# A change to a kernel

A Trainium2 kernel in raw Bass. Each change is traced through the code before it is run; then its result is given, and at the end why.

## The inputs

From the reference program:

~~~python
D_MODEL = 1024
BATCH = 1
SEQ = 256
DEPTH = 2
CTX_LEN = 256
GRID_W = 64
EPS = 1e-6
SSM_WIDTH = 512
SSM_GROUP = 16
SSM_GROUPS = SSM_WIDTH // SSM_GROUP
SSM_STATE = 64
DT_MIN = 0.001
DT_MAX = 0.1
RET_WIDTH = 512
RET_HEADS = 4
RET_HEAD_DIM = RET_WIDTH // RET_HEADS
RET_CHUNK = 128
ROPE_BASE = 10000.0
PEER_HEADS = 8
PEER_NKEYS = 128
PEER_EXPERTS = PEER_NKEYS * PEER_NKEYS
PEER_DKEY = 128
PEER_TOPK = 16
PEER_BLOCK = 128
IN_COLS = SSM_WIDTH + 4 * RET_WIDTH + 2 * D_MODEL
IN_SPLITS = (SSM_WIDTH, SSM_WIDTH + RET_WIDTH, SSM_WIDTH + 2 * RET_WIDTH,
             SSM_WIDTH + 3 * RET_WIDTH, SSM_WIDTH + 4 * RET_WIDTH,
             SSM_WIDTH + 4 * RET_WIDTH + D_MODEL)
kernel_name = "hybrid_s5_retention_peer_diffusion_trunk"
~~~

The reference program's inputs, by name, type and shape:

~~~text
x: float32 [1, 256, 1024]
c: float32 [1, 1024]
ctx: float32 [1, 256, 1024]
c_ctx: float32 [1024]
w_mod: float32 [2, 1024, 6144]
b_mod: float32 [2, 6144]
norm1_g: float32 [2, 1024]
norm2_g: float32 [2, 1024]
w_in: float32 [2, 1024, 4608]
ssm_B_re: float32 [2, 32, 64, 16]
ssm_B_im: float32 [2, 32, 64, 16]
ssm_C_re: float32 [2, 32, 16, 64]
ssm_C_im: float32 [2, 32, 16, 64]
ssm_D: float32 [2, 512]
ssm_lam_re_f: float32 [2, 32, 64]
ssm_lam_im_f: float32 [2, 32, 64]
ssm_log_dt_f: float32 [2, 32]
ssm_lam_re_b: float32 [2, 32, 64]
ssm_lam_im_b: float32 [2, 32, 64]
ssm_log_dt_b: float32 [2, 32]
w_ssm_glu: float32 [2, 512, 2048]
ret_decay_f: float32 [2, 4]
ret_decay_b: float32 [2, 4]
w_ret_up: float32 [2, 512, 1024]
w_out: float32 [2, 1024, 1024]
peer_w_q: float32 [2, 1024, 1024]
peer_sub_keys: float32 [2, 8, 2, 128, 64]
peer_u: float32 [2, 16384, 1024]
peer_v: float32 [2, 16384, 1024]
final_norm_g: float32 [1024]
~~~

## The kernel

This version passes the check below. Parts that the changes do not touch are left out, as marked.

~~~python
import math
from contextlib import ExitStack
import concourse.bass as bass
import numpy as np
from concourse import mybir
P = 128
DM = 1024
KD = DM // P
CTX, SEQ = 256, 256
TL = CTX + SEQ
DEPTH = 2
SSM = 512
# ... lines 13 to 15 left out
GRID_W = 64
EPS = 1e-6
NH, NK, TOPK = 8, 128, 16
CANDS = TOPK + (TOPK - 1) * TOPK // 2
HALF = 64
RING = 4
SLOT = 2048
MOD_UNITS = 24
# ... lines 24 to 26 left out
MERGE_UNITS, OUT_UNITS, WQ_UNITS = 8, 4, 4
# ... lines 28 to 37 left out
C_N = 693
# ... lines 39 to 50 left out
LANES = DEPTH * NG
B_FRE, B_FIM, B_BRE, B_BIM, B_RE, B_IM, B_CRE, B_CIM = range(8)
STAGES = [("mod", 0, 0)]
for _l in range(DEPTH):
# ... lines 55 to 74 stand in the diff
        out[st] = base
        base += units_of(st)
    return out
BASE = first_units()
# ... lines 79 to 93 stand in the diff
    return [s for s in STAGES if s[0] in ("norm1", "norm2", "final")].index(st)
class Chain:
    def __init__(self, eng, sem):
        self.eng, self.sem, self.n, self.extra = eng, sem, 0, None
    def value(self):
        return self.n if self.extra is None else self.extra + self.n
    def link(self, ins):
        self.mark(ins)
        self.eng.wait_ge(self.sem, self.value())
# ... lines 103 to 105 left out
    def loop(self, i, per):
        self.start, self.per, self.extra = self.n, per, i * per
    def end(self, turns):
        assert self.n - self.start == self.per, (self.n - self.start, self.per)
        self.n, self.extra = self.start + turns * self.per, None
def build_program(nc, a, until=None):
    stages = STAGES if until is None else STAGES[:until]
    ctx = ExitStack()
    with ctx:
        def sb(name, shape, dt=F32, on=ctx):
            return on.enter_context(nc.sbuf_tensor(name, shape, dt))
        def sem(name):
            return ctx.enter_context(nc.semaphore(name))
        lend = ExitStack()
        xT = sb("xT", [P, KD, TL], on=lend)
        lend.close()
        lend = ExitStack()
        hot = sb("hot", [P, 4, 2, 4, P], on=lend)
        lend.close()
        ehi = sb("ehi", [P, 4, DM], F32R)
        cst = sb("cst", [P, C_N])
# ... lines 127 to 129 left out
        modT = sb("modT", [P, DEPTH, 6, KD, 2])
# ... lines 131 to 135 left out
        zeros = sb("zeros", [P, P])
# ... lines 137 to 188 left out
        first = ExitStack()
# ... lines 190 to 192 left out
        first = ExitStack()
# ... lines 194 to 197 left out
        wlB = sb("wlB", [P, 2, 256], F32R, on=first)
        first.close()
        sb("first_space", [P, KD * 2 * 384 + 3 * 384], on=peer)
        over = ExitStack()
        gateB = sb("gateB", [P, NK, 256], on=over)
        over.close()
        h2n = sb("h2n", [P, DM], on=peer)
# ... lines 205 to 210 stand in the diff
        ga = sb("ga", [P, NK], on=over)
# ... lines 212 to 218 stand in the diff
        rs2 = sb("rs2", [P, 256], on=over)
        h2T = sb("h2T", [P, KD, 256], on=over)
        mrow1 = sb("mrow1", [P, 6 * DM], on=over)
        qrT = sb("qrT", [P, NH, 256], on=over)
        keys = sb("keys", [P, NH, 256], on=over)
        sc = sb("sc", [P, 2, NH * 2, NK], on=over)
        sc2 = sb("sc2", [P, 4, NK], on=over)
# ... lines 226 to 240 left out
        over = ExitStack()
        yout = sb("yout", [P, 3, DM], on=over)
        over.close()
        over = ExitStack()
# ... lines 245 to 247 left out
        ps = ctx.enter_context(nc.psum_tensor("ps", [P, 8, 512], F32))
# ... lines 249 to 253 left out
        x_low_back, x_half_back, x_back = sem("x_low_back"), sem("x_half_back"), sem("x_back")
# ... lines 255 to 276 left out
        gates_on, sg_ready, m_ready, x_ready = sem("gates_on"), sem("sg_ready"), sem("m_ready"), sem("x_ready")
# ... lines 278 to 281 left out
        hot_ready, gate_ps, gate_ready = sem("hot_ready"), sem("gate_ps"), sem("gate_ready")
        uhi_ready, ulo_ready, vhi_ready, vlo_ready = sem("uhi_ready"), sem("ulo_ready"), sem("vhi_ready"), sem("vlo_ready")
        a_ready, act_ready, w_ready, y_ready, y_col = (
# ... lines 285 to 290 stand in the diff
        ident = cst[:, C_ID:C_ID + P]
        iota = cst[:, C_IOTA:C_IOTA + P]
        eps = cst[:, C_EPS:C_EPS + 1]
# ... lines 294 to 297 left out
        def arrived(eng, u, i=None, per=0):
            n = 16 * (u // RING + 1)
            eng.wait_ge(unit_in[u % RING], n if i is None else i * (16 * per // RING) + n)
        def unit_used(eng, u, i=None, per=0):
            n = u // RING + 1
            eng.wait_ge(used[u % RING], n if i is None else i * (per // RING) + n)
# ... lines 304 to 306 left out
        def count(eng, s, n):
            eng.wait_ge(s, n + CREDIT[s.name])
# ... lines 309 to 314 left out
        def gather_arrived(eng, slot, i):
            eng.wait_ge(gather_in[slot % 2], i * 32 + 16 * (slot // 2 + 1))
        block = ctx.enter_context(nc.Block())
        @block.sync
        def _(sp):
            sp.dma_start(cst[:, :], a["consts"]).then_inc(const_in, 16)
            sp.dma_start(par[:, :], a["params"]).then_inc(const_in, 16)
            sp.dma_start(xT[:, :, :], a["x_t"]).then_inc(const_in, 16)
            def load(u, src, i=None, per=0):
                n = u // RING
                if i is None:
                    if n >= 1:
                        sp.wait_ge(used[u % RING], n)
                else:
                    sp.wait_ge(used[u % RING], i * (per // RING) + n)
                w = src.shape[-1]
                sp.dma_start(ring[:, u % RING, 0:w], src).then_inc(unit_in[u % RING], 16)
            def stream(u, src, count):
                head = RING if u < RING else 0
                for k in range(head):
                    load(u + k, src[k])
                turns_ = (count - head) // RING
                with sp.Fori(0, turns_) as i:
                    for k in range(RING):
                        load(u + head + k, src[bass.ds(i * RING + (head + k), 1)].rearrange("o p n -> (o p) n"), i, RING)
            for st in stages:
# ... lines 341 to 344 left out
                elif kind == "front":
                    for k in range(FRONT_UNITS):
                        load(u + k, a["w_front"][l, k])
                    sp.wait_ge(h_ready, KD * (norms_before(("norm1", l, 0)) + 1))
                    sp.dma_start(mcst[:, :], a["mixer_consts"]).then_inc(mcst_in, 16)
                elif kind == "s5":
                    def taps(i):
                        n = 4 * l + i
                        sp.wait_ge(kbar_ready, n + 1)
                        scratch = a["k_scratch"][n]
                        sp.dma_start(scratch, kbar[:, :, :]).then_inc(k_out, 16)
                        sp.wait_ge(k_out, 16 * (n + 1))
                        for b in range(T8):
                            src = scratch.rearrange("(j r) g x -> r g j x", j=4)[0:16, :, :, 16 * b:16 * b + P]
                            dst = mk[16 * b:16 * b + 16, :, :].rearrange("p (g j) x -> p g j x", g=2)
                            sp.dma_start(dst, src).then_inc(m_in, 16)
# ... lines 361 to 374 left out
                elif kind == "merge":
                    stream(u, a["w_merge"][l], MERGE_UNITS)
                    stream(u + MERGE_UNITS, a["w_out"][l], OUT_UNITS)
                elif kind == "route":
                    stream(u, a["w_q"][l], WQ_UNITS)
                    if h == 1:
                        sp.wait_ge(h_ready, KD * (norms_before(("norm2", l, h)) + 1))
                        sp.dma_start(keys[:, :, :], a["keys"][l]).then_inc(keys_in, 16)
# ... lines 383 to 391 stand in the diff
                    sp.wait_ge(stored, 16)
        @block.gpsimd
        def _(pool):
            for st in stages:
                kind, l, h = st
                if kind == "route":
                    p = passes_before(st)
                    if p + 1 == routes_by(l):
                        pool.wait_ge(h_ready, KD * (norms_before(("norm2", l, h)) + 1))
                        pool.dma_start(a["x_scratch"], xT[:, :, :]).then_inc(x_held, 16)
                    for tb in range(2):
                        pool.wait_ge(eq_ready, 2 * p + tb + 1)
                        e4 = eq[:, tb, 0, :, :].rearrange("p (h k) a -> p h k a", h=NH)
                        t4 = topf[:, tb, 0::2, :].unsqueeze(2).to_broadcast([P, NH, TOPK, TOPK])
                        pool.tensor_tensor(e4, e4, t4, ALU.mult).then_inc(eq_times, 1)
                elif kind == "experts":
# ... lines 408 to 427 stand in the diff
            def mm(out, w, x, start, stop, **k):
                return pe.matmul(out, w, x, start=start, stop=stop, **k)
            def norm_mean(st, sqb, w):
                n = norms_before(st)
                for k in range(KD):
                    pe.wait_ge(sq_ready, KD * n + k + 1)
                    last = mm(ps[:, 7, 0:w], cst[:, C_ONES_D:C_ONES_D + P], sqb[:, k, :], k == 0, k == KD - 1)
# ... lines 435 to 453 left out
            for st in stages:
# ... lines 455 to 489 left out
                elif kind == "s5":
                    lo, hi = layer_width(l)
                    w_ = hi - lo
# ... lines 493 to 634 left out
                elif kind == "merge":
                    lo, hi = layer_width(l)
                    w_ = hi - lo
                    pe.wait_ge(ys_ready, 4 * (l + 1))
                    pe.wait_ge(yr_ready, l + 1)
                    for j in range(MERGE_UNITS):
# ... lines 641 to 644 left out
                        for part in range(3):
                            src = gT if part == 2 else uT
# ... lines 647 to 651 left out
                    for j in range(OUT_UNITS):
                        v = u + MERGE_UNITS + j
                        arrived(pe, v)
                        if j >= 2:
                            pe.wait_ge(x_ready, X_COUNT[st] + j - 1)
# ... lines 657 to 662 left out
                elif kind == "route":
                    p = passes_before(st)
                    def queries(k):
                        arrived(pe, u + k)
                        if k >= 2:
                            pe.wait_ge(qr_ready, WQ_UNITS * p + k - 1)
# ... lines 669 to 676 left out
                    def scores(k):
                        pe.wait_ge(qr_ready, WQ_UNITS * p + k + 1)
                        if k >= 2:
                            pe.wait_ge(score_ready, WQ_UNITS * p + k - 1)
# ... lines 681 to 691 left out
                    pe.wait_ge(score_ready, WQ_UNITS * (p + 1))
# ... lines 693 to 698 left out
                    for tb in range(2 if h else 1):
                        for k in range(3):
                            last = pe.transpose(ps[:, tb, k * P:(k + 1) * P], pick[:, tb, k, :], ident)
                    if not h:
                        for c in range(KD):
# ... lines 704 to 727 stand in the diff
                        hi, lo_ = ehi[:, k % 2, :], elo[:, v % RING, 0:DM]
                        for c in range(KD):
                            s_ = slice(c * P, (c + 1) * P)
                            if l:
                                mm(ps[:, 4 + k % 4, :], hi[:, s_], h2[:, c, :, :].rearrange("p s t -> p (s t)"), c == 0, False)
                                last = mm(ps[:, 4 + k % 4, 0:256], lo_[:, s_], h2[:, c, 0, :], False, c == KD - 1)
                            else:
                                o = ps[:, 6 + k % 2, 0:384]
                                mm(o, hi[:, s_], h2[:, c, 0, :], c == 0, False)
                                mm(o, hi[:, s_], h2[:, c, 1, :], False, False)
                                last = mm(o, lo_[:, s_], h2[:, c, 0, :], False, c == KD - 1)
                        last.then_inc(a_ready, 1)
                    def down(k, i):
                        v = u + k
                        pe.wait_ge(vlo_ready, i * RING + (ub + k + 1))
                        count(pe, w_ready, i * RING + (ub + k + 1))
                        hi, lo_ = ehi[:, 2 + k % 2, :], elo[:, v % RING, DM:2 * DM]
                        for tb in range(tiles):
                            t_ = slice(tb * P, (tb + 1) * P)
                            for w_, val in ((wh, hi), (wh, lo_), (wl, hi)):
                                for n in range(2):
                                    last = mm(ps[:, 2 * tb + n, :], w_[:, k % 2, t_], val[:, n * 512:(n + 1) * 512],
# ... lines 750 to 781 stand in the diff
            act.wait_ge(const_in, 48)
            def squares(st, sqb, lo, w):
                for k in range(KD):
                    act.activation(sqb[:, k, :], xT[:, k, lo:lo + w], ACT.Square).then_inc(sq_ready, 1)
# ... lines 786 to 789 left out
            def shifted(st, dst, w, lo, row):
                n = norms_before(st)
                for k in range(KD):
                    act.wait_ge(h_scaled, KD * n + k + 1)
                    for hf in range(w // 256):
                        side = hf if w > 256 else lo // CTX
# ... lines 796 to 802 left out
            def mod_rows(u, row, first, n, bank):
                with act.Fori(0, n // RING) as i:
                    for k in range(RING):
                        unit_used(act, u + k, i, RING)
                        act.activation(row[:, bass.ds(i * (256 * RING) + 256 * (first + k), 256)],
                                       ps[:, bank + k, 0:256], ACT.Copy).then_inc(mod_row, 1)
            for st in stages:
                kind, l, h = st
                u = BASE[st]
                if kind == "mod":
# ... lines 813 to 821 left out
                    act.activation(sp_(S_COS), sp_(S_T2), ACT.Sin, scale=-1.0,
                                   bias=cst[:, C_HPI:C_HPI + 1]).then_inc(s5_trig, 1)
                    stddev(("norm1", 0, 0), rs1, TL)
                    mod_rows(u, mrow0, 0, MOD_UNITS, 0)
                elif kind == "norm1":
                    if l:
                        act.wait_ge(x_ready, X_COUNT[st])
                        act.wait_ge(x_back, 16 * passes_done(st))
# ... lines 830 to 832 left out
                elif kind == "norm2" or kind == "final":
                    act.wait_ge(x_ready, X_COUNT[st])
                    if passes_done(st):
                        act.wait_ge(x_back, 16 * passes_done(st))
# ... lines 837 to 840 left out
                elif kind == "front":
# ... lines 842 to 847 left out
                    for k in range(FRONT_UNITS):
                        unit_used(act, u + k)
                        b = 2 * (k % 2)
                        if k < 4:
                            src = ps[:, b:b + 2, :].rearrange("p b (t c) -> p (b t) c", c=256)
                            if k < 2:
                                dst = unat[:, 16 * k:16 * k + 16, :, :].rearrange("p g r c -> p r g c")
                                src = src.rearrange("p r (g c) -> p r g c", c=16)
                            else:
                                dst = vN[:, :, (k - 2) * 256:(k - 1) * 256]
                        else:
                            dst, src = kT[:, 2 * k - 8:2 * k - 6, :], ps[:, b:b + 2, :]
                        act.activation(dst, src, ACT.Copy).then_inc(proj_out, 1)
                elif kind == "s5":
                    lo, hi = layer_width(l)
                    w_ = hi - lo
# ... lines 864 to 912 left out
                    for i in range(S5_ITER):
                        ahead = i + 1 < S5_ITER
# ... lines 915 to 929 left out
                elif kind == "ret":
# ... lines 931 to 939 left out
                    for hd in range(RH):
                        act.wait_ge(o_ps, l * RH + hd + 1)
                        act.activation(oT[:, hd, lo:hi], ps[:, 6 + hd % 2, lo:hi], ACT.Copy).then_inc(o_copied, 1)
# ... lines 943 to 948 left out
                elif kind == "merge":
                    lo, hi = layer_width(l)
                    w_ = hi - lo
                    act.wait_ge(yr_ready, l + 1)
                    for j in range(MERGE_UNITS):
# ... lines 954 to 956 left out
                        act.activation(sgb[:, j % 2, 0:w_], ps[:, 2 + j % 2, 0:w_], ACT.Sigmoid).then_inc(sg_ready, 1)
                elif kind == "route":
                    p = passes_before(st)
                    def scores_out(k):
                        act.wait_ge(score_out, WQ_UNITS * p + k + 1)
                        b = 2 + 2 * (k % 2)
                        act.activation(sc[:, :, 4 * k:4 * k + 4, :].rearrange("p t a n -> p t (a n)"), ps[:, b:b + 2, :],
                                       ACT.Copy).then_inc(score_ready, 1)
                    for k in range(WQ_UNITS):
                        unit_used(act, u + k)
                        act.activation(qrT[:, 2 * k:2 * k + 2, :],
                                       ps[:, k % 2, :].rearrange("p (a b) -> p a b", a=2), ACT.Copy).then_inc(qr_ready, 1)
# ... lines 969 to 978 left out
                    idxT = peer_tiles(l)[1]
                    if h:
                        act.activation(idxT[:, :, 0:256].rearrange("p k (b t) -> p b k t", b=2),
                                       ps[:, 0:2, 0:3 * P].rearrange("p b (k t) -> p b k t", k=3), ACT.Copy
                                       ).then_inc(pick_col, 1)
                    else:
                        act.activation(h2n[:, :], ps[:, 4:6, :].rearrange("p b d -> p (b d)"), ACT.Copy)
# ... lines 986 to 1015 stand in the diff
                        if k >= 2 or not isinstance(i, int):
                            act.wait_ge(a_ready, i * RING + (ub + k - 1))
                        act.activation(ehi[:, k % 2, :], ring[:, (u + k) % RING, 0:DM], ACT.Copy).then_inc(uhi_ready, 1)
# ... lines 1019 to 1028 stand in the diff
                        unit_used(act, u + k - 2, i, RING)
                        act.activation(ehi[:, 2 + k % 2, :], ring[:, (u + k) % RING, DM:2 * DM], ACT.Copy
                                       ).then_inc(vhi_ready, 1)
                        if not l:
                            gathered(k, i)
                        act.wait_ge(a_ready, i * RING + (ub + k + 1))
                        count(act, w_ready, i * RING + (ub + k - 1))
                        if l:
                            act.activation(actT[:, k % 2, :], ps[:, 4 + k % 4, 0:256], ACT.Copy).then_inc(a_copied, 1)
                            act.wait_ge(sum_ready, i * RING + (k + 1))
                            act.activation(actT[:, k % 2, :], actT[:, k % 2, :], ACT.Gelu).then_inc(act_ready, 1)
                        else:
# ... lines 1041 to 1057 stand in the diff
            link = own.link
            v = nc.vector
            dve.wait_ge(const_in, 48)
            for s_ in (mod_row, gate_ready, gate_ps, w_ready):
                dve.sem_inc(s_, CREDIT[s_.name])
# ... lines 1063 to 1065 left out
            def normed(st, rs, w, dst, lo, gains, done):
                if st != ("norm1", 0, 0):
                    inverted(st, rs, w)
                for k in range(KD):
                    for hf in range(w // 256):
                        side = hf if w > 256 else lo // CTX
                        s_ = slice(hf * 256, hf * 256 + 256)
# ... lines 1073 to 1089 left out
            for st in stages:
# ... lines 1091 to 1142 left out
                elif kind == "front":
# ... lines 1144 to 1147 left out
                    turns = scr[:, 2:4, :].rearrange("p a b -> p (a b)")[:, 0:NG * 17].rearrange("p (a b) -> p a b", b=17).bitcast(I32)
# ... lines 1149 to 1323 left out
                elif kind == "merge":
# ... lines 1325 to 1333 left out
                    for j in range(OUT_UNITS):
                        unit_used(dve, u + MERGE_UNITS + j)
                        for t in range(2):
                            for side in range(lo // CTX, 2):
                                k = 2 * j + t
                                xs = xT[:, k, CTX * side:CTX * side + 256]
# ... lines 1340 to 1343 left out
                elif kind == "route":
# ... lines 1345 to 1418 left out
                    if not h:
                        dve.wait_ge(pick_ready, p + 1)
                        v.tensor_copy(gval[:, :], pick[:, 1, 2, :])
                        link(v.scalar_tensor_tensor(place[:, 0:P], pick[:, 1, 0, :], float(NK), pick[:, 1, 1, :],
                                                    ALU.mult, ALU.add))
                        v.tensor_copy(gidx[:, :], place[:, 0:P]).then_inc(gidx_ready, 1)
                    half = next_mod(st)
# ... lines 1426 to 1478 stand in the diff
                        r = (u + k) % RING
                        v.tensor_tensor(elo[:, r, DM:2 * DM], ring[:, r, DM:2 * DM], ehi[:, 2 + b, :].bitcast(F32),
                                        ALU.subtract).then_inc(vlo_ready, 1)
                        if l:
                            dve.wait_ge(a_copied, i * RING + (k + 1))
                            v.tensor_tensor(actT[:, b, :], actT[:, b, :], ps[:, 4 + k % 4, 256:512], ALU.add
                                            ).then_inc(sum_ready, 1)
                        else:
# ... lines 1487 to 1519 stand in the diff
    c[:, C_ONES_D:C_ONES_D + P] = 1.0 / DM
    c[:, C_ONES_H:C_ONES_H + P] = 1.0 / P
    c[:, C_IOTA:C_IOTA + P] = np.arange(P)
# ... lines 1523 to 1543 left out
    for d in range(P):
        at = (t // GRID_W if d < 64 else t % GRID_W).astype(np.float32) * freqs[d % 32]
# ... lines 1546 to 1551 left out
def layouts(i):
# ... lines 1553 to 1556 left out
    def tiles(w, per, n=P):
# ... lines 1558 to 1565 left out
    glu, up = f("w_ssm_glu"), f("w_ret_up")
# ... lines 1567 to 1606 left out
def kernel(**inputs):
    import concourse.bacc as bacc
    from concourse.bass_utils import run_bass_kernel_spmd
    nc = bacc.Bacc("TRN2", target_bir_lowering=False, num_devices=1, dynamic_dma_scratch_size=8192)
    arrays = layouts(inputs)
# ... lines 1612 to 1617 stand in the diff
    got = r.results[0]["out_t"]
    return np.ascontiguousarray(got.transpose(1, 0, 2).reshape(DM, SEQ).T)[None]
~~~

## The check

Each version is built for the chip and then run in the instruction-level simulator with its race detector on. The run must end, and the outputs must be finite and agree with the reference within bounds. A version can fail by a data race, a semaphore race, a deadlock, NaN or inf, wrong values, a read of memory that it has not written, or a refusal by the build. The simulator fills memory that was never written with NaN and refuses most reads of bytes that still belong to an earlier tile.

## Change 1, to the kernel above

~~~diff
--- before.py
+++ after.py
@@ -55,20 +55,15 @@
     STAGES += [("norm1", _l, 0), ("front", _l, 0), ("s5", _l, 0), ("ret", _l, 0), ("merge", _l, 0)]
     for _h in ((1, 0) if _l < DEPTH - 1 else (1,)):
         STAGES += [("norm2", _l, _h), ("route", _l, _h)]
-    for _s in range(2 if _l < DEPTH - 1 else 1):
-        STAGES += [("gates", _l, _s), ("experts", _l, _s)]
+    STAGES += [("gates", _l, 0), ("experts", _l, 0)]
 STAGES += [("final", 0, 1)]
 def next_mod(stage):
     return {("route", 0, 1): 0, ("route", 0, 0): 1}.get(stage)
 def dense_tokens(l):
     return 384 if l < DEPTH - 1 else 256
-def sweep_units(l):
-    return NK // 2 if l < DEPTH - 1 else NK
-def closes(stage):
-    return stage[0] == "experts" and (stage[1] == DEPTH - 1 or stage[2] == 1)
 def units_of(stage):
     return {"mod": MOD_UNITS, "front": FRONT_UNITS, "s5": 4 * S5_ITER, "ret": DIST_UNIT,
-            "merge": MERGE_UNITS + OUT_UNITS, "route": WQ_UNITS + MOD_UNITS // 2 * (next_mod(stage) is not None), "experts": sweep_units(stage[1])}.get(stage[0], 0)
+            "merge": MERGE_UNITS + OUT_UNITS, "route": WQ_UNITS + MOD_UNITS // 2 * (next_mod(stage) is not None), "experts": NK}.get(stage[0], 0)
 def first_units():
     base, out = 0, {}
     for st in STAGES:
@@ -79,15 +74,18 @@
 X_COUNT, _n = {}, 0
 for _st in STAGES:
     X_COUNT[_st] = _n
-    _n += OUT_UNITS if _st[0] == "merge" else closes(_st)
+    _n += OUT_UNITS if _st[0] == "merge" else _st[0] == "experts"
 def passes_before(st):
     return [s for s in STAGES if s[0] == "norm2"].index(("norm2", st[1], st[2]))
 def passes_done(st):
-    return sum(closes(s) for s in STAGES[:STAGES.index(st)])
+    return sum(s[0] == "experts" for s in STAGES[:STAGES.index(st)])
 def units_before(st):
-    return sum(sweep_units(s[1]) for s in STAGES[:STAGES.index(st)] if s[0] == "experts")
+    return NK * passes_done(st)
 def groups_before(st):
     return sum(dense_tokens(s[1]) // 4 for s in STAGES[:STAGES.index(st)] if s[0] == "gates")
+NEAR, BACK = NK // 2, 16
+def spills_before(st):
+    return sum(dense_tokens(s[1]) // 8 for s in STAGES[:STAGES.index(st)] if s[0] == "gates" and s[1] < DEPTH - 1)
 def routes_by(l):
     return 2 if l < DEPTH - 1 else 3
 def norms_before(st):
@@ -205,6 +203,9 @@
         gidx = sb("gidx", [P, NK], U32, on=peer)
         gval = sb("gval", [P, NK], on=peer)
         over = ExitStack()
+        spill = sb("spill", [P, 2, NK - NEAR, 8], on=over)
+        over.close()
+        over = ExitStack()
         actA = sb("actA", [P, 2, 384], on=over)
         whA = sb("whA", [P, 2, 384], F32R, on=over)
         wlA = sb("wlA", [P, 2, 384], F32R, on=over)
@@ -212,7 +213,7 @@
         gw = sb("gw", [P, NK], on=over)
         gbuf = sb("gbuf", [P, 2, 2 * DM], on=over)
         yg = sb("yg", [P, DM], on=over)
-        gateA = sb("gateA", [P, NK // 2, 384], on=over)
+        gateA = sb("gateA", [P, 384 // 8, NEAR, 8], on=over)
         over.close()
         over = ExitStack()
         sq2 = sb("sq2", [P, KD, 256], on=over)
@@ -285,6 +286,7 @@
             sem("a_ready"), sem("act_ready"), sem("w_ready"), sem("y_ready"), sem("y_col"))
         gidx_ready, dot_ready, gw_ready, acc_done = sem("gidx_ready"), sem("dot_ready"), sem("gw_ready"), sem("acc_done")
         acc_zero = sem("acc_zero")
+        spill_out, gate_back = sem("spill_out"), sem("gate_back")
         gather_in = [sem(f"gather_in{b}") for b in range(2)]
         y_copied, a_copied, sum_ready = sem("y_copied"), sem("a_copied"), sem("sum_ready")
         fin_ready = sem("fin_ready")
@@ -383,9 +385,31 @@
                     half = next_mod(st)
                     if half is not None:
                         stream(u + WQ_UNITS, a["w_mod"][l + 1, MOD_UNITS // 2 * half:MOD_UNITS // 2 * (half + 1)], MOD_UNITS // 2)
+                elif kind == "gates" and l < DEPTH - 1:
+                    gb, e = groups_before(st), BASE[("experts", l, 0)]
+                    for k in range(RING):
+                        load(e + k, a["experts"][l, k])
+                    with sp.Fori(0, dense_tokens(l) // 16) as i:
+                        for b in range(2):
+                            count(sp, gate_ready, i * 4 + (gb + 2 * b + 2))
+                            sp.dma_start(a["gate_scratch"][bass.ds(i * 2 + b, 1)].rearrange("o p n t -> (o p) n t"),
+                                         spill[:, b, :, :]).then_inc(spill_out, 16)
+                elif kind == "experts" and l < DEPTH - 1:
+                    back = a["gate_scratch"].rearrange("m p n t -> p m n t")
+                    def turns(first, n):
+                        with sp.Fori(0, n) as i:
+                            for k in range(RING):
+                                load(u + first + k, a["experts"][l, bass.ds(i * RING + (first + k), 1)].rearrange(
+                                    "o p n -> (o p) n"), i, RING)
+                    for b in range(NEAR // BACK):
+                        turns(RING + BACK * b, BACK // RING)
+                        s_ = slice(BACK * b, BACK * (b + 1))
+                        sp.wait_ge(spill_out, 16 * (spills_before(st)))
+                        count(sp, w_ready, units_before(st) + BACK * (b + 1))
+                        sp.dma_start(gateA[:, :, s_, :], back[:, :, s_, :]).then_inc(gate_back, 16)
+                    turns(RING + NEAR, (NK - NEAR) // RING - 1)
                 elif kind == "experts":
-                    n = sweep_units(l)
-                    stream(u, a["experts"][l, n * h:n * (h + 1)], n)
+                    stream(u, a["experts"][l], NK)
                 elif kind == "final":
                     sp.wait_ge(fin_ready, KD)
                     sp.dma_start(a["out"], fout[:, :, :]).then_inc(stored, 16)
@@ -408,20 +432,19 @@
                     if l < DEPTH - 1:
                         pool.wait_ge(gidx_ready, 1)
                         pool.wait_ge(pick_col, 2)
-                        for k in range(NK // 2 * h, NK // 2 * (h + 1)):
+                        for k in range(NK):
                             if k >= 2:
                                 pool.wait_ge(acc_done, k - 1)
                             pool.indirect_dma_start(gbuf[:, k % 2, :], None, a["expert_rows"],
                                                     bass.IndirectOffsetOnAxis(gidx[:, k:k + 1], 0)
                                                     ).then_inc(gather_in[k % 2], 16)
-                    if closes(st):
-                        lo_, up_ = slice(0, KD // 2), slice(KD // 2, KD)
-                        mine, other = slice(CTX, TL), slice(0, CTX)
-                        pool.wait_ge(a_ready, units_before(st) + sweep_units(l))
-                        pool.dma_start(xT[:, lo_, :], a["x_scratch"][:, lo_, :]).then_inc(x_low_back, 16)
-                        pool.wait_ge(y_ready, l + 1)
-                        pool.dma_start(xT[:, up_, mine], a["x_scratch"][:, up_, mine]).then_inc(x_half_back, 16)
-                        pool.dma_start(xT[:, up_, other], a["x_scratch"][:, up_, other]).then_inc(x_back, 16)
+                    lo_, up_ = slice(0, KD // 2), slice(KD // 2, KD)
+                    mine, other = slice(CTX, TL), slice(0, CTX)
+                    pool.wait_ge(a_ready, units_before(st) + NK)
+                    pool.dma_start(xT[:, lo_, :], a["x_scratch"][:, lo_, :]).then_inc(x_low_back, 16)
+                    pool.wait_ge(y_ready, l + 1)
+                    pool.dma_start(xT[:, up_, mine], a["x_scratch"][:, up_, mine]).then_inc(x_half_back, 16)
+                    pool.dma_start(xT[:, up_, other], a["x_scratch"][:, up_, other]).then_inc(x_back, 16)
         @block.tensor
         def _(pe):
             pe.wait_ge(const_in, 48)
@@ -704,24 +727,22 @@
                             last = pe.transpose(ps[:, 4 + c // 4, (c % 4) * P:(c % 4) * P + P], h2T[:, c, P:2 * P], ident)
                     last.then_inc(pick_ps, 1)
                 elif kind == "gates":
-                    gb, nj = groups_before(st), sweep_units(l)
+                    gb = groups_before(st)
                     with pe.Fori(0, dense_tokens(l) // 16) as i:
                         for g in range(4):
                             count(pe, gate_ready, i * 4 + (gb + g - 3))
                             pe.wait_ge(hot_ready, i * 4 + (gb + g + 1))
                             pe.wait_ge(hot_times, i * 4 + (gb + g + 1))
-                            o = ps[:, 4 + g, :] if l else ps[:, 6 + g // 2, (g % 2) * 256:(g % 2) * 256 + 256]
                             for t in range(4):
-                                last = mm(o[:, t * nj:(t + 1) * nj], hot[:, g, 0, t, :], hot[:, g, 1, t, 0:nj], True, True)
+                                last = mm(ps[:, 4 + g, t * P:(t + 1) * P], hot[:, g, 0, t, :], hot[:, g, 1, t, :], True, True)
                             last.then_inc(gate_ps, 1)
                 elif kind == "experts":
-                    ub, nu, tiles = units_before(st), sweep_units(l), dense_tokens(l) // P
+                    ub, tiles = units_before(st), dense_tokens(l) // P
                     h2, _, _, _, wh, wl = peer_tiles(l)
                     count(pe, gate_ready, groups_before(st))
                     pe.wait_ge(pick_col, routes_by(l))
-                    if h == 0:
-                        for b in range(2 * tiles):
-                            mm(ps[:, b, :], zeros[:, :], cst[:, 0:512], True, False)
+                    for b in range(2 * tiles):
+                        mm(ps[:, b, :], zeros[:, :], cst[:, 0:512], True, False)
                     def up(k, i):
                         v = u + k
                         pe.wait_ge(ulo_ready, i * RING + (ub + k + 1))
@@ -750,32 +771,31 @@
                                               False, False)
                         last.then_inc(used[v % RING], 1)
                     up(0, 0)
-                    with pe.Fori(0, nu // RING - 1) as i:
+                    with pe.Fori(0, NK // RING - 1) as i:
                         for k in range(RING):
                             up(k + 1, i)
                             down(k, i)
                     for k in range(RING):
                         if k < RING - 1:
-                            up(k + 1, nu // RING - 1)
-                        down(k, nu // RING - 1)
-                    if closes(st):
-                        for b in range(2 * tiles):
-                            last = mm(ps[:, b, :], zeros[:, :], cst[:, 0:512], False, True)
-                        last.then_inc(y_ready, 1)
-                        if l:
-                            for tb in range(2):
-                                pe.wait_ge(y_copied, 3 + tb + 1)
-                                for d in range(KD):
-                                    last = pe.transpose(ps[:, 4 + d // 2, (d % 2) * 256 + tb * P:(d % 2) * 256 + tb * P + P],
-                                                        yout[:, tb, d * P:(d + 1) * P], ident)
-                        else:
-                            pe.wait_ge(y_copied, 3)
-                            pe.wait_ge(acc_done, NK)
+                            up(k + 1, NK // RING - 1)
+                        down(k, NK // RING - 1)
+                    for b in range(2 * tiles):
+                        last = mm(ps[:, b, :], zeros[:, :], cst[:, 0:512], False, True)
+                    last.then_inc(y_ready, 1)
+                    if l:
+                        for tb in range(2):
+                            pe.wait_ge(y_copied, 3 + tb + 1)
                             for d in range(KD):
-                                s_ = slice(d * P, (d + 1) * P)
-                                for q, part in enumerate((yout[:, 2, s_], yg[:, s_], yout[:, 0, s_], yout[:, 1, s_])):
-                                    last = pe.transpose(ps[:, d, q * P:(q + 1) * P], part, ident)
-                        last.then_inc(y_col, 1)
+                                last = pe.transpose(ps[:, 4 + d // 2, (d % 2) * 256 + tb * P:(d % 2) * 256 + tb * P + P],
+                                                    yout[:, tb, d * P:(d + 1) * P], ident)
+                    else:
+                        pe.wait_ge(y_copied, 3)
+                        pe.wait_ge(acc_done, NK)
+                        for d in range(KD):
+                            s_ = slice(d * P, (d + 1) * P)
+                            for q, part in enumerate((yout[:, 2, s_], yg[:, s_], yout[:, 0, s_], yout[:, 1, s_])):
+                                last = pe.transpose(ps[:, d, q * P:(q + 1) * P], part, ident)
+                    last.then_inc(y_col, 1)
         @block.scalar
         def _(act):
             own = Chain(act, act_own)
@@ -986,30 +1006,34 @@
                         act.activation(idxT[:, :, 256:384], ps[:, 0, 0:3 * P].rearrange("p (k t) -> p k t", k=3), ACT.Copy
                                        ).then_inc(pick_col, 1)
                 elif kind == "gates":
-                    gb, nj, ng = groups_before(st), sweep_units(l), dense_tokens(l) // 4
+                    gb, ng = groups_before(st), dense_tokens(l) // 4
                     _, idxT, gate, _, _, _ = peer_tiles(l)
                     def columns(n):
                         count(act, gate_ps, gb + n + 2)
-                        dst = gate[:, :, 4 * n:4 * n + 8]
+                        b, m = 4 + n % 4, n // 2
+                        src = ps[:, b:b + 2, :].rearrange("p b (t n) -> p n b t", n=NK)
                         if l:
-                            b = 4 + n % 4
-                            src = ps[:, b:b + 2, :].rearrange("p b (t n) -> p n b t", n=nj)
-                            dst = dst.rearrange("p n (b t) -> p n b t", b=2)
+                            dst = gate[:, :, 4 * n:4 * n + 8].rearrange("p n (b t) -> p n b t", b=2)
+                            act.activation(dst, src, ACT.Copy).then_inc(gate_ready, 2)
                         else:
-                            src = ps[:, 6 + n // 2 % 2, :].rearrange("p (t n) -> p n t", n=nj)
-                        act.activation(dst, src, ACT.Copy).then_inc(gate_ready, 2)
+                            near, far = gate[:, m, :, :], spill[:, m % 2, :, :]
+                            act.activation(near.rearrange("p n (b t) -> p n b t", b=2), src[:, 0:NEAR, :, :], ACT.Copy)
+                            if m >= 2:
+                                act.wait_ge(spill_out, 16 * (spills_before(st) + m - 1))
+                            act.activation(far.rearrange("p n (b t) -> p n b t", b=2), src[:, NEAR:NK, :, :], ACT.Copy
+                                           ).then_inc(gate_ready, 2)
                     for n in range(ng):
                         act.wait_ge(hot_eq, gb + n + 1)
                         for t in range(3):
                             k = 4 * n + t
-                            o = hot[:, n % 4, 1, t, 0:nj]
+                            o = hot[:, n % 4, 1, t, :]
                             last = act.activation(o, o, ACT.Copy, scale=idxT[:, 2, k:k + 1])
                         last.then_inc(hot_times, 1)
                         if n % 2 and n > 2:
                             columns(n - 3)
                     columns(ng - 2)
                 elif kind == "experts":
-                    ub, nu = units_before(st), sweep_units(l)
+                    ub = units_before(st)
                     actT = peer_tiles(l)[3]
                     def u_high(k, i):
                         arrived(act, u + k, i, RING)
@@ -1019,10 +1043,11 @@
                     act.wait_ge(x_held, 16 * (l + 1))
                     u_high(0, 0)
                     u_high(1, 0)
+                    if not l:
+                        act.wait_ge(spill_out, 16 * spills_before(st))
                     def gathered(k, i):
-                        s_ = nu * h + k
-                        act.wait_ge(dot_ready, i * RING + (s_ + 1))
-                        at = slice(s_, s_ + 1) if isinstance(i, int) and i == 0 else bass.ds(i * RING + s_, 1)
+                        act.wait_ge(dot_ready, i * RING + (k + 1))
+                        at = bass.ds(i * RING + k, 1)
                         own.link(act.activation(ga[:, at], ga[:, at], ACT.Gelu))
                         act.activation(gw[:, at], ga[:, at], ACT.Copy, scale=gval[:, at]).then_inc(gw_ready, 1)
                     def step(k, i, ahead):
@@ -1041,17 +1066,16 @@
                             act.activation(actT[:, k % 2, :], ps[:, 6 + k % 2, 0:384], ACT.Gelu).then_inc(act_ready, 1)
                         if ahead:
                             u_high(k + 2, i)
-                    with act.Fori(0, nu // RING - 1) as i:
+                    with act.Fori(0, NK // RING - 1) as i:
                         own.loop(i, 0 if l else RING)
                         for k in range(RING):
                             step(k, i, True)
-                        own.end(nu // RING - 1)
+                        own.end(NK // RING - 1)
                     for k in range(RING):
-                        step(k, nu // RING - 1, k < 2)
-                    if closes(st):
-                        act.wait_ge(y_ready, l + 1)
-                        for tb in range(dense_tokens(l) // P):
-                            act.activation(yout[:, tb, :], ps[:, 2 * tb:2 * tb + 2, :], ACT.Copy).then_inc(y_copied, 1)
+                        step(k, NK // RING - 1, k < 2)
+                    act.wait_ge(y_ready, l + 1)
+                    for tb in range(dense_tokens(l) // P):
+                        act.activation(yout[:, tb, :], ps[:, 2 * tb:2 * tb + 2, :], ACT.Copy).then_inc(y_copied, 1)
         @block.vector
         def _(dve):
             own = Chain(dve, dve_own)
@@ -1426,53 +1450,48 @@
                     if half is not None:
                         mod_tables(l + 1, 3 * half, 3 * half + 3, 2)
                 elif kind == "gates":
-                    gb, nj = groups_before(st), sweep_units(l)
+                    gb = groups_before(st)
                     idxT = peer_tiles(l)[1]
                     dve.wait_ge(pick_col, routes_by(l))
                     dve.wait_ge(x_held, 16 * (l + 1))
-                    if h:
-                        unit_used(dve, u - 1)
-                    keys_ = iota[:, nj * h:nj * (h + 1)]
                     for n in range(dense_tokens(l) // 4):
                         g, k = n % 4, 4 * n + 3
                         count(dve, gate_ps, gb + n - 3)
-                        v.tensor_tensor(hot[:, g, 1, 0:3, 0:nj], keys_.unsqueeze(1).to_broadcast([P, 3, nj]),
-                                        idxT[:, 1, 4 * n:4 * n + 3].unsqueeze(2).to_broadcast([P, 3, nj]), ALU.is_equal
+                        v.tensor_tensor(hot[:, g, 1, 0:3, :], iota.unsqueeze(1).to_broadcast([P, 3, P]),
+                                        idxT[:, 1, 4 * n:4 * n + 3].unsqueeze(2).to_broadcast([P, 3, P]), ALU.is_equal
                                         ).then_inc(hot_eq, 1)
-                        v.tensor_scalar(hot[:, g, 1, 3, 0:nj], keys_, idxT[:, 1, k:k + 1], idxT[:, 2, k:k + 1],
+                        v.tensor_scalar(hot[:, g, 1, 3, :], iota, idxT[:, 1, k:k + 1], idxT[:, 2, k:k + 1],
                                         ALU.is_equal, ALU.mult)
                         v.tensor_tensor(hot[:, g, 0, :, :], iota.unsqueeze(1).to_broadcast([P, 4, P]),
                                         idxT[:, 0, 4 * n:4 * n + 4].unsqueeze(2).to_broadcast([P, 4, P]), ALU.is_equal
                                         ).then_inc(hot_ready, 1)
                 elif kind == "experts":
-                    ub, nu = units_before(st), sweep_units(l)
+                    ub = units_before(st)
                     _, _, gate, actT, wh, wl = peer_tiles(l)
                     def u_low(k, i):
                         dve.wait_ge(uhi_ready, i * RING + (ub + k + 1))
                         r = (u + k) % RING
                         v.tensor_tensor(elo[:, r, 0:DM], ring[:, r, 0:DM], ehi[:, k % 2, :].bitcast(F32), ALU.subtract
                                         ).then_inc(ulo_ready, 1)
-                    if not l and not h:
+                    if not l:
                         v.memset(yg[:, :], 0.0).then_inc(acc_zero, 1)
                     u_low(0, 0)
                     u_low(1, 0)
                     def dot(k, i):
-                        s_ = nu * h + k
-                        gather_arrived(dve, s_, i)
-                        at = slice(s_, s_ + 1) if isinstance(i, int) and i == 0 else bass.ds(i * RING + s_, 1)
+                        gather_arrived(dve, k, i)
+                        at = bass.ds(i * RING + k, 1)
                         rows = gbuf[:, k % 2, 0:DM]
                         v.scalar_tensor_tensor(rows, rows, 1.0, h2n[:, :], ALU.mult, ALU.mult, accum_out=ga[:, at]
                                                ).then_inc(dot_ready, 1)
                     def add_row(k, i):
-                        s_ = nu * h + k
-                        dve.wait_ge(gw_ready, i * RING + (s_ + 1))
+                        dve.wait_ge(gw_ready, i * RING + (k + 1))
                         dve.wait_ge(acc_zero, 1)
-                        dve.wait_ge(acc_done, i * RING + s_)
-                        at = slice(s_, s_ + 1) if isinstance(i, int) and i == 0 else bass.ds(i * RING + s_, 1)
+                        dve.wait_ge(acc_done, i * RING + k)
+                        at = bass.ds(i * RING + k, 1)
                         v.scalar_tensor_tensor(yg[:, :], gbuf[:, k % 2, DM:2 * DM], gw[:, at], yg[:, :], ALU.mult, ALU.add
                                                ).then_inc(acc_done, 1)
-                    def step(k, i, ahead):
-                        b = k % 2
+                    def step(k, i, ahead, first=0):
+                        b, k = k % 2, first + k
                         if not l:
                             dot(k, i)
                         dve.wait_ge(vhi_ready, i * RING + (ub + k + 1))
@@ -1487,33 +1506,46 @@
                             add_row(k, i)
                         dve.wait_ge(act_ready, i * RING + (ub + k + 1))
                         unit_used(dve, u + k - 2, i, RING)
-                        g = gate[:, bass.ds(i * RING + k, 1), :].rearrange("p o t -> p (o t)")
-                        link(v.tensor_tensor(actT[:, b, :], actT[:, b, :], g, ALU.mult))
+                        w_ = actT[:, b, :]
+                        if l:
+                            g = gate[:, bass.ds(i * RING + k, 1), :].rearrange("p o t -> p (o t)")
+                        else:
+                            g = gate[:, :, bass.ds(i * RING + k % NEAR, 1), :].rearrange("p m o t -> p m (o t)")
+                            w_ = w_.rearrange("p (m t) -> p m t", t=8)
+                        link(v.tensor_tensor(w_, w_, g, ALU.mult))
                         link(v.tensor_copy(wh[:, b, :], actT[:, b, :]))
                         v.tensor_tensor(wl[:, b, :], actT[:, b, :], wh[:, b, :].bitcast(F32), ALU.subtract
                                         ).then_inc(w_ready, 1)
                         if ahead:
                             u_low(k + 2, i)
-                    with dve.Fori(0, nu // RING - 1) as i:
-                        own.loop(i, 2 * RING)
-                        for k in range(RING):
-                            step(k, i, True)
-                        own.end(nu // RING - 1)
+                    def turns(first, n):
+                        with dve.Fori(0, n) as i:
+                            own.loop(i, 2 * RING)
+                            for k in range(RING):
+                                step(k, i, True, first)
+                            own.end(n)
+                    if l:
+                        turns(0, NK // RING - 1)
+                    else:
+                        turns(0, NEAR // RING)
+                        for q in range((NK - NEAR) // BACK):
+                            dve.wait_ge(gate_back, 16 * (q + 1))
+                            at_end = NEAR + BACK * (q + 1) == NK
+                            turns(NEAR + BACK * q, BACK // RING - at_end)
                     for k in range(RING):
-                        step(k, nu // RING - 1, k < 2)
-                    if closes(st):
-                        dve.wait_ge(x_low_back, 16 * (l + 1))
-                        dve.wait_ge(y_col, l + 1)
-                        for k in range(KD):
-                            if k == KD // 2:
-                                dve.wait_ge(x_half_back, 16 * (l + 1))
-                                if not l:
-                                    dve.wait_ge(x_back, 16)
-                            for side in range(l, 2):
-                                xs = xT[:, k, CTX * side:CTX * side + 256]
-                                y_ = ps[:, 4 + k // 2, (k % 2) * 256:(k % 2) * 256 + 256] if l else ps[:, k, CTX * side:CTX * side + 256]
-                                last = v.scalar_tensor_tensor(xs, y_, modT[:, l, 5, k, side:side + 1], xs, ALU.mult, ALU.add)
-                        last.then_inc(x_ready, 1)
+                        step(k, 0, k < 2, NK - RING)
+                    dve.wait_ge(x_low_back, 16 * (l + 1))
+                    dve.wait_ge(y_col, l + 1)
+                    for k in range(KD):
+                        if k == KD // 2:
+                            dve.wait_ge(x_half_back, 16 * (l + 1))
+                            if not l:
+                                dve.wait_ge(x_back, 16)
+                        for side in range(l, 2):
+                            xs = xT[:, k, CTX * side:CTX * side + 256]
+                            y_ = ps[:, 4 + k // 2, (k % 2) * 256:(k % 2) * 256 + 256] if l else ps[:, k, CTX * side:CTX * side + 256]
+                            last = v.scalar_tensor_tensor(xs, y_, modT[:, l, 5, k, side:side + 1], xs, ALU.mult, ALU.add)
+                    last.then_inc(x_ready, 1)
 def constants():
     c = np.zeros((P, C_N), np.float32)
     c[:, C_ID:C_ID + P] = np.eye(P)
@@ -1612,6 +1644,7 @@
     aps = {k: nc.dram_tensor(f"in_{k}", a.shape, F32, kind="ExternalInput").ap() for k, a in arrays.items()}
     aps["out"] = nc.dram_tensor("out_t", (P, KD, SEQ), F32, kind="ExternalOutput").ap()
     aps["x_scratch"] = nc.dram_tensor("x_scratch", (P, KD, TL), F32, kind="Internal").ap()
+    aps["gate_scratch"] = nc.dram_tensor("gate_scratch", (384 // 8, P, NK - NEAR, 8), F32, kind="Internal").ap()
     aps["k_scratch"] = nc.dram_tensor("k_scratch", (4 * DEPTH, P, 2, 240), F32, kind="Internal").ap()
     build_program(nc, aps)
     r = run_bass_kernel_spmd(nc, [{f"in_{k}": a for k, a in arrays.items()}], core_ids=[0])
~~~

### Trace

1. The hunks in order.
 - STAGES: layer 0 has one gates and one experts stage in place of two. `units_of` is NK=128 for every experts stage, and `closes` and `sweep_units` go.
 - Counters: `units_before` becomes NK * passes_done. NEAR=64, BACK=16 and `spills_before` are new.
 - SBUF: `spill` [P,2,64,8] is an overlay, and `gateA` becomes [P,48,64,8].
 - Semaphores `spill_out` and `gate_back`.
 - sync: a gates branch (preload, spill DMAs) and a layer-0 experts branch (loads, four return DMAs).
 - gpsimd: 128 gathers, closing reads unconditional.
 - tensor: gate matmuls in banks 4 to 7 for both layers.
 - scalar: columns split into near and far, plus spill waits.
 - vector: full iota, `turns` with `first`, and gate_back waits.
 - DRAM: `gate_scratch` (48,P,64,8).

2. Space. gateA was 64*384*4 = 98304 bytes and is now 48*64*8*4 = 98304. spill is 2*64*8*4 = 4096 bytes, in an overlay that starts where actA (3072) and whA (3072) start, so the total does not grow.

3. Can spill be overwritten by actA or whA while DMAs still read it? ACT has `act.wait_ge(spill_out, 16 * spills_before(st))` before the step loop. spills_before for layer-0 experts is 384//8 = 48, so the value is 768, the total of all 48 DMAs. whA is written by DVE only after act_ready, which follows. Closed. The earlier tenant, sq2, is read in norm2, well ahead of routing and of the hot matmuls.

4. PSUM in layer-0 gates. Group n writes bank 4+n%4, four times 128 columns, which is exactly 512 fp32. Its reuse is held by `count(pe, gate_ready, i * 4 + (gb + g - 3))`. The copies of `columns(n)` read banks b and b+1, and gate_ready += 2 rides on the far copy, after the near copy on ACT's strict FIFO. The route transposes in banks 4 and 5 are copied to h2n before the second pick_col increment, and DVE waits `pick_col` at routes_by(0)=2 before any hot_ready. The zeroing of banks 0 to 5 in experts follows `count(pe, gate_ready, groups_before(st))`, 96 groups. Closed.

5. Data path of the spill. sync trip i, b gives m = 2i+b and waits gate_ready at gb+2m+2. For m=0 that is 2, for m=1 it is 4, for m=47 it is 96, each matching ACT's += 2. The slot is m%2 on both sides and row m of gate_scratch is written once. The return DMAs wait for spill_out 768, so all rows have landed before any is read back.

6. Return slots. For b=0 sync waits w_ready 16 above ub, so units 0 to 15 have read their gate columns, since `w_ready` is raised by the wl write after two links. DMA b then overwrites slots 16b to 16b+15. DVE unit 64 uses 64%64 = 0, unit 79 uses 15, and the tail unit 124 uses 60. Indices agree.

7. Can the sync queue deadlock? For b=0 it loads units 4 to 19; unit 19 waits for unit 15's use. w_ready 16 is then already met. For b=3 it loads units 52 to 67, the last waiting for unit 63, which needs no returned gate. u_low(65) needs only units already in that batch. Then units 68 to 127 take 15 turns. DVE waits gate_back 16 only after unit 63, when the b=0 DMA has long been issued. No cycle.

8. DVE turns: 16 turns for units 0 to 63, then 4, 4, 4 and 3 turns, and a four-unit tail, 31 turns plus the tail, 128 units. `own.loop(i, 2 * RING)` resets start each time, and two links per step give 8. Buffer parity uses the local k%2, and first is always even. Gather slots: k=64 gives gather_in[0] at 16*33, consistent with 64 gathers per semaphore.

9. Does each wait on `gate_back` identify its DMA? The four copies all carry `.then_inc(gate_back, 16)` from sync. Between the b=0 copy and the b=1 copy sync runs loads, `wait_ge(spill_out, 768)` (already true) and a w_ready wait at 32. None of these waits for gate_back. w_ready 32 shows that units 16 to 31 were multiplied, and those read original near gates, not returned ones. So copy 1 can be issued with copy 0 in flight, and copies 2 and 3 likewise. DVE's first gate_back wait, `16 * (q + 1)` = 16, comes after unit 63. With all four outstanding, 16 can be made of 10 engine increments of copy 0 and 6 of copy 1. The Trainium skill's DMA page says that a DMA's engines post their increments independently, that completion is not FIFO per issuing queue, and that two DMAs in flight on one semaphore let a wait pass before the earlier has landed. Unit 64 would then read slot 0 with nothing ordering it after copy 0.

10. Is it the same for `spill_out`? sync issues DMA m=0 after gate_ready 2 and DMA m=1 after gate_ready 4. ACT produces m=1 without a spill wait, since `if m >= 2` guards it. So DMAs 0 and 1 may both be in flight. At m=2 ACT waits `16 * (spills_before(st) + m - 1)` = 16*(0+1) = 16, with a possible total of 32. Increments of DMA 1 can supply part of that 16, and ACT would then overwrite slot 0 while DMA 0 still reads it. At m=3 the wait is 32, while DMA 2 may have been issued after gate_ready 6: the same ambiguity, up to m=47. Nothing printed orders DMA m+1 behind DMA m's completion. This pair comes first in time, in layer 0's gates stage.

11. Contrast with the retained code: `unit_in[u % RING]` and `gather_in[slot % 2]` give one semaphore per slot, and the next DMA on each waits for the slot's consumer. `k_out` has sync wait 16*(n+1) before continuing. const_in is waited for at its full 48. The two new semaphores have neither protection for their partial waits, so the suspicion stays open.

12. Forecast: addresses, counts and queue progress agree, and values should come out right on an ordinary schedule. The partial waits on spill_out, met from m=2 by increments of two DMAs in flight, are a semaphore race on the first loop of layer 0's gates, and gate_back repeats it later. A data race on spill slot 0 is its consequence, ranked second.

Verdict before the run: it fails with a semaphore race (chance of passing: 14 in 100).

### Result

The version failed with a semaphore race.

~~~text
SemaphoreRace: Activation (I-6073) waits for semaphore $199 spill_out >= 16, which can be met by SP (I-410) (incremented it to 16) and also by SP (I-420) (incremented it to 32): on hardware the wait may pass after either.
~~~

## Trying a fix

Step 10 found this fault: Activation's m=2 wait for `spill_out` >= 16 can be filled by either of two SP copies in flight, the one counted to 16 or the one counted to 32. Step 9 names the same slip on `gate_back`. SP must see each copy complete before issuing the next; that needs no new semaphore.

~~~diff
--- before.py
+++ after.py
@@ -393,4 +393,5 @@
                         for b in range(2):
                             count(sp, gate_ready, i * 4 + (gb + 2 * b + 2))
+                            sp.wait_ge(spill_out, i * 32 + 16 * (spills_before(st) + b))
                             sp.dma_start(a["gate_scratch"][bass.ds(i * 2 + b, 1)].rearrange("o p n t -> (o p) n t"),
                                          spill[:, b, :, :]).then_inc(spill_out, 16)
@@ -407,4 +408,6 @@
                         sp.wait_ge(spill_out, 16 * (spills_before(st)))
                         count(sp, w_ready, units_before(st) + BACK * (b + 1))
+                        if b:
+                            sp.wait_ge(gate_back, 16 * b)
                         sp.dma_start(gateA[:, :, s_, :], back[:, :, s_, :]).then_inc(gate_back, 16)
                     turns(RING + NEAR, (NK - NEAR) // RING - 1)
~~~

Copy m of the spill now starts only after `spill_out` holds 16*m, so its increments follow all that ACT's wait for 16*m counts. Return copy b likewise follows `gate_back` at 16*b. Both new waits need only copies already issued, so no cycle arises, and SBUF and semaphore totals stay. The remaining risk is a later fault in the return path or the values, which the first stop hid; steps 6 to 8 found none. Chance of passing: 84 in 100.

The patched version passed the check.

The run confirms that both waits build and end, with no race and right values; the patched version was not run on a chip. The `spill_out` wait cures the fault but keeps two spill copies from overlapping. "SP must see each copy complete" is false: one semaphore per slot would do. The `gate_back` wait was not tested alone, and "the same slip on `gate_back`" is false: loads between the return copies already order them.

## Why change 1 failed

The rule is on the Trainium skill's DMA page: engines post their increments independently, so two DMAs in flight on one semaphore can fill a wait before the earlier has landed. Before the change the gates stayed in `gateA` and no DMA carried them. By that page a chip would be harmed: ACT could overwrite a slot still being read, and wrong far gates would reach `gate_scratch` (not run).

The trace in hindsight. The forecast was right, and step 10 decided it.

Step 9 is false in "copy 1 can be issued with copy 0 in flight". Copy 1 needs `w_ready` 32, so units 20 to 31 must have arrived, and sync issues their loads after copy 0. All are 128-partition transfers on 16 engines, and the DMA page says that an engine's semaphore increment lands after its earlier writes. So copy 0 has landed by then. The later copies follow likewise.

Step 11 overlooks this ordering on `gate_back`, and step 12's "gate_back repeats it later" is therefore false. The run does not decide this, since the patched version adds a wait there. Step 3's remark on sq2's readers rests on left-out lines.

To carry over. When a change puts several DMAs on one completion semaphore, check for each partial wait the increments that it does not count: each is safe if it is ordered after the wait or after the increments that the wait counts. Count loads that must arrive in between as possible ordering, engine by engine.
